# Reordering the chunk-level GLA work on the tensor engine: placement and timing of the diagonal scores, the key transposes and the state-update products in PSUM bank 7

A Trainium2 kernel in raw Bass, reviewed for correctness before it was run.

## The reference

~~~python
import jax, jax.numpy as jnp
from jax import lax
import numpy as np
D_MODEL = 1024
BATCH = 1
SEQ = 2048
DEPTH = 1
D_MIX = D_MODEL
GLA_HEADS = 4
GLA_DV = 128
GLA_DK = 64
GLA_KEY = GLA_HEADS * GLA_DK
GLA_VAL = GLA_HEADS * GLA_DV
GATE_RANK = 16
GATE_TAU = 16.0
CHUNK = 64
CONV_CH = D_MIX - GLA_VAL
CONV_GROUPS = 8
CONV_W = 31
D_FF = 4 * D_MODEL
EPS = 1e-6
OFF_Q = 0
OFF_K = OFF_Q + GLA_KEY
OFF_V = OFF_K + GLA_KEY
OFF_G = OFF_V + GLA_VAL
OFF_A = OFF_G + GLA_VAL
OFF_C = OFF_A + GATE_RANK
D_IN = OFF_C + 2 * CONV_CH
kernel_name = "hybrid_gla_conformer_conv_block"
def rmsnorm(x, g):
    xf = x.astype(jnp.float32)
    y = xf * lax.rsqrt(jnp.mean(xf * xf, axis=-1, keepdims=True) + EPS)
    return (y * g.astype(jnp.float32)).astype(x.dtype)
def gla_chunked(q, k, v, log_a):
    B, S, H, DK = q.shape
    DV = v.shape[-1]
    nc = S // CHUNK
    def to_chunks(t):
        return t.astype(jnp.float32).reshape(B, nc, CHUNK, H, t.shape[-1]).transpose(1, 0, 3, 2, 4)
    qc, kc, vc, ac = map(to_chunks, (q, k, v, log_a))
    bc = jnp.cumsum(ac, axis=3)
    causal = jnp.tril(jnp.ones((CHUNK, CHUNK), dtype=bool))
    def step(state, inp):
        qi, ki, vi, bi = inp
        o_inter = jnp.einsum('bhcd,bhde->bhce', qi * jnp.exp(bi), state)
        diff = bi[:, :, :, None, :] - bi[:, :, None, :, :]
        decay = jnp.exp(jnp.where(causal[:, :, None], diff, -jnp.inf))
        scores = jnp.einsum('bhid,bhjd,bhijd->bhij', qi, ki, decay)
        o_intra = jnp.einsum('bhij,bhje->bhie', scores, vi)
        b_last = bi[:, :, -1, :]
        k_dec = ki * jnp.exp(b_last[:, :, None, :] - bi)
        new_state = jnp.exp(b_last)[..., None] * state + jnp.einsum('bhcd,bhce->bhde', k_dec, vi)
        return new_state, o_inter + o_intra
    s0 = jnp.zeros((B, H, DK, DV), jnp.float32)
    _, o = lax.scan(step, s0, (qc, kc, vc, bc))
    return o.transpose(1, 0, 3, 2, 4).reshape(B, S, H, DV).astype(v.dtype)
def causal_depthwise_conv(u, w, b):
    u_pad = jnp.pad(u, ((0, 0), (CONV_W - 1, 0), (0, 0)))
    y = lax.conv_general_dilated(
        u_pad, w[:, None, :].astype(u.dtype), window_strides=(1,), padding='VALID',
        dimension_numbers=('NWC', 'WIO', 'NWC'), feature_group_count=u.shape[-1])
    return y + b.astype(u.dtype)
def channel_group_norm(u, g, b):
    B, S, C = u.shape
    uf = u.astype(jnp.float32).reshape(B, S, CONV_GROUPS, C // CONV_GROUPS)
    mu = jnp.mean(uf, axis=-1, keepdims=True)
    var = jnp.mean(jnp.square(uf - mu), axis=-1, keepdims=True)
    y = ((uf - mu) * lax.rsqrt(var + EPS)).reshape(B, S, C)
    return (y * g.astype(jnp.float32) + b.astype(jnp.float32)).astype(u.dtype)
def setup_inputs(seed: int = 0) -> dict:
    key = jax.random.key(seed)
    ks = jax.random.split(key, 16)
    f32 = jnp.float32
    nrm = lambda k, shape, s: jax.random.normal(k, shape, f32) * s
    return {
        "x": jax.random.normal(ks[0], (BATCH, SEQ, D_MODEL), f32),
        "norm1_g": 1.0 + nrm(ks[1], (DEPTH, D_MODEL), 0.02),
        "w_in": nrm(ks[2], (DEPTH, D_MODEL, D_IN), D_MODEL ** -0.5),
        "w_gate_up": nrm(ks[3], (DEPTH, GATE_RANK, GLA_KEY), GATE_RANK ** -0.5),
        "b_gate": nrm(ks[4], (DEPTH, GLA_KEY), 0.1),
        "gla_norm_g": 1.0 + nrm(ks[5], (DEPTH, GLA_DV), 0.02),
        "conv_w": nrm(ks[6], (DEPTH, CONV_W, CONV_CH), CONV_W ** -0.5),
        "conv_b": nrm(ks[7], (DEPTH, CONV_CH), 0.02),
        "conv_norm_g": 1.0 + nrm(ks[8], (DEPTH, CONV_CH), 0.02),
        "conv_norm_b": nrm(ks[9], (DEPTH, CONV_CH), 0.02),
        "w_out": nrm(ks[10], (DEPTH, D_MIX, D_MODEL), D_MIX ** -0.5),
        "norm2_g": 1.0 + nrm(ks[11], (DEPTH, D_MODEL), 0.02),
        "w_mlp_in": nrm(ks[12], (DEPTH, D_MODEL, D_FF), D_MODEL ** -0.5),
        "w_mlp_out": nrm(ks[13], (DEPTH, D_FF, D_MODEL), D_FF ** -0.5),
        "final_norm_g": 1.0 + nrm(ks[14], (D_MODEL,), 0.02),
    }
def reference(x, norm1_g, w_in, w_gate_up, b_gate, gla_norm_g, conv_w, conv_b,
              conv_norm_g, conv_norm_b, w_out, norm2_g, w_mlp_in, w_mlp_out,
              final_norm_g):
    B, S, _ = x.shape
    h = x
    for l in range(DEPTH):
        xn = rmsnorm(h, norm1_g[l])
        proj = jnp.einsum('bsd,de->bse', xn, w_in[l])
        q = proj[..., OFF_Q:OFF_K].reshape(B, S, GLA_HEADS, GLA_DK) * (GLA_DK ** -0.5)
        k = proj[..., OFF_K:OFF_V].reshape(B, S, GLA_HEADS, GLA_DK)
        v = proj[..., OFF_V:OFF_G].reshape(B, S, GLA_HEADS, GLA_DV)
        g = proj[..., OFF_G:OFF_A]
        z = proj[..., OFF_A:OFF_C]
        a_logit = jnp.einsum('bsr,rk->bsk', z, w_gate_up[l]) + b_gate[l]
        log_a = (jax.nn.log_sigmoid(a_logit.astype(jnp.float32)) / GATE_TAU).reshape(B, S, GLA_HEADS, GLA_DK)
        o_gla = gla_chunked(q, k, v, log_a)
        o_gla = rmsnorm(o_gla, gla_norm_g[l]).reshape(B, S, GLA_VAL) * jax.nn.silu(g)
        c_in = proj[..., OFF_C:OFF_C + CONV_CH]
        c_gate = proj[..., OFF_C + CONV_CH:D_IN]
        u = c_in * jax.nn.sigmoid(c_gate)
        u = causal_depthwise_conv(u, conv_w[l], conv_b[l])
        o_conv = jax.nn.silu(channel_group_norm(u, conv_norm_g[l], conv_norm_b[l]))
        mixed = jnp.concatenate([o_gla, o_conv], axis=-1)
        h = h + jnp.einsum('bse,ed->bsd', mixed, w_out[l])
        hn = rmsnorm(h, norm2_g[l])
        ff = jnp.square(jax.nn.relu(jnp.einsum('bsd,df->bsf', hn, w_mlp_in[l])))
        h = h + jnp.einsum('bsf,fd->bsd', ff, w_mlp_out[l])
    return rmsnorm(h, final_norm_g)
_drawn_inputs = setup_inputs
def setup_inputs(seed=0):
    import zlib
    import numpy as np
    out = dict(_drawn_inputs(seed))
    spreads = {}
    factors = {'norm1_g': 2.837,
     'b_gate': 3.227,
     'gla_norm_g': 6.154,
     'conv_b': 12.181,
     'conv_norm_g': 46.253,
     'conv_norm_b': 46.171,
     'norm2_g': 9.822,
     'final_norm_g': 8.237}
    for name, (base, spread) in spreads.items():
        noise = np.random.default_rng([zlib.crc32(name.encode()), seed]).standard_normal(out[name].shape)
        drawn = base * np.exp(spread * noise) if base else spread * noise
        out[name] = __import__('jax').numpy.asarray(drawn.astype(out[name].dtype))
    for name, factor in factors.items():
        out[name] = (out[name] * factor).astype(out[name].dtype)
    return out
~~~

## The kernel before

This version passed the check below.

Parts that the change does not touch are left out, as marked.

~~~python
import math
from contextlib import ExitStack
import concourse.bass as bass
from concourse import mybir
F32 = mybir.dt.float32
F32R = mybir.dt.float32r
BF16 = mybir.dt.bfloat16
I32 = mybir.dt.int32
ALU = mybir.AluOpType
ACT = mybir.ActivationFunctionType
P = 128
D_MODEL = 1024
SEQ = 2048
HEADS = 4
DV = 128
DK = 64
KEY = HEADS * DK
VAL = HEADS * DV
RANK = 16
TAU = 16.0
CONV_CH = D_MODEL - VAL
CONV_GROUP = CONV_CH // 8
TAPS = 31
HALO = TAPS - 1
D_FF = 4 * D_MODEL
EPS = 1e-6
OFF_Q = 0
OFF_K = OFF_Q + KEY
OFF_V = OFF_K + KEY
OFF_G = OFF_V + VAL
OFF_A = OFF_G + VAL
OFF_C = OFF_A + RANK
KT = D_MODEL // P
BLK = 512
NB = SEQ // BLK
TT = BLK // P
CT = CONV_CH // P
PAIRS = HEADS // 2
LEVELS = [64, 32, 16, 8, 4, 2, 1]
NL = len(LEVELS)
NE = NL + 2
Z_HI, Z_LO, Z_HI_AGAIN = (slice(i * 2 * RANK, (i + 1) * 2 * RANK) for i in range(3))
Z_ROWS = 3 * 2 * RANK
UNIT = 512
STAGES = 3
SLOTS = 4
CONV_UNITS = 2 * 2 * CT
FRONT_UNITS = CONV_UNITS + 2 * (KEY // P) * 2 + KT + 2 * HEADS
OUT_UNITS = 2 * KT
BLOCK_UNITS = FRONT_UNITS + OUT_UNITS
OUT_END = BLOCK_UNITS - CONV_UNITS
FIRST_UNITS = FRONT_UNITS + OUT_UNITS
HALF = 1024
NH = SEQ // HALF
HT = HALF // P
FC = 256
FT = FC // P
NF = D_FF // FC
UP = 2 * FT
NW = NH * NF
N_PLAIN = 1
NS = NW - N_PLAIN
TURN = NF - N_PLAIN
NQ = 7
RING = 4
UP_LEAD = 4
LEAD = 3
DOWN_RAW = 3
ND = NQ * NF
NT = 2 * TT
LAST_TILE_MAJOR = 3
# ... lines 72 to 75 left out
ALL_TAPS = TAPS * CT
PAIR_TAPS = 2 * TAPS
COLUMNS = ("conv_gate", "conv_in", "qk", "g")
COLUMN_HALVES = ("conv_gate_a", "conv_in_a", "qk_a", "g_a")
WEIGHT_STEPS = COLUMNS + COLUMN_HALVES + ("v", "out")
ORDER = [
# ... lines 82 to 238 left out
def hybrid_block(nc, x, norm1_g, w_in, w_gate_up, b_gate, gla_norm_g, conv_w, conv_b, conv_norm_g,
                 conv_norm_b, w_out, norm2_g, w_mlp_in, w_mlp_out, final_norm_g, out):
    with ExitStack() as ctx:
        place = {}
        def sb(name, shape, dt=F32):
            tile = ctx.enter_context(nc.sbuf_tensor(name, shape, dt))
# ... lines 245 to 249 left out
        def sem(name):
            return ctx.enter_context(nc.semaphore(name))
        h_dram = nc.dram_tensor("h_dram", [SEQ, D_MODEL], F32).ap()
# ... lines 253 to 284 left out
        w_kept = nc.dram_tensor("w_kept", [FIRST_UNITS, P, 2, UNIT], F32).ap()
# ... lines 286 to 311 left out
        KB = 1024
# ... lines 313 to 341 left out
        mul_kept = nc.dram_tensor("mul_kept", [len(PRE_LOW), P, 4, 512], F32).ap()
# ... lines 343 to 348 left out
        f_kept = nc.dram_tensor("f_kept", [NQ, NF, P, NH, 512], F32).ap()
# ... lines 350 to 353 left out
        DOWN_AT = (("o_sb", 0), ("o_sb", 12 * KB), ("wt", 0), ("mix_hi", 0))
# ... lines 355 to 361 left out
        acc = ctx.enter_context(nc.psum_tensor("acc", [P, 8, 512], F32))
# ... lines 363 to 393 left out
        v_pe = sem("v_pe")
        v_ld = [sem(f"v_ld{k}") for k in range(KT)]
        v_hi_ok = sem("v_hi_ok")
        v_lo_ok = sem("v_lo_ok")
        v_st = sem("v_st")
        v_first = sem("v_first")
        v_ok = sem("v_ok")
        silu_ok = sem("silu_ok")
        tap_ok = sem("tap_ok")
        cn_mean_pe, cn_dev, cn_sq, cn_var_pe, cn_ln, cn_rs, cn_n, cn_f, cn_hi, cn_lo = (
            sem(n) for n in ("cn_mean_pe", "cn_dev", "cn_sq", "cn_var_pe", "cn_ln", "cn_rs", "cn_n",
                             "cn_f", "cn_hi", "cn_lo"))
        gn_sq, gn_sum_pe, gn_ln, gn_rs, gn_n, gn_f, gn_hi, gn_lo = (
            sem(n) for n in ("gn_sq", "gn_sum_pe", "gn_ln", "gn_rs", "gn_n", "gn_f", "gn_hi", "gn_lo"))
        gn_sq_lo, cn_part_hi, cn_part_lo = (sem(n) for n in ("gn_sq_lo", "cn_part_hi", "cn_part_lo"))
        expo_ok = sem("expo_ok")
        fac_ok = sem("fac_ok")
        ke_ok = sem("ke_ok")
        qe_ok = sem("qe_ok")
        score_pe = sem("score_pe")
        kT_pe = sem("kT_pe")
        kT_ok = sem("kT_ok")
        probs_ok = sem("probs_ok")
        o_pe = sem("o_pe")
        o_ok = sem("o_ok")
        upd_pe = sem("upd_pe")
        state_ok = sem("state_ok")
        out_pe = sem("out_pe")
        res_ld = [sem(f"res_ld{i}") for i in range(2)]
        g2_ld = sem("g2_ld")
        gf_ld = sem("gf_ld")
        m_ld = [sem(f"m_ld{i}") for i in range(2)]
        hn_ld = sem("hn_ld")
        sq_ok = sem("sq_ok")
        rs_ok = sem("rs_ok")
        hn_ok = sem("hn_ok")
        tr_pe = sem("tr_pe")
        tr_ok = sem("tr_ok")
        up_hi_ok = sem("up_hi_ok")
        up_lo_ok = sem("up_lo_ok")
        up_pe = sem("up_pe")
        relu_ok = sem("relu_ok")
        f_ok = [sem(f"f_ok{i}") for i in range(UP)]
# ... lines 437 to 468 left out
        PROGRAM = mixer_steps()
        LAST_UNIT = NB * BLOCK_UNITS - KT
# ... lines 471 to 509 left out
        H_BLOCK = dict(h11=h11_first, h12=h12_first, h21=h21, h22=h22)
# ... lines 511 to 516 left out
        LOWS = 2 * TT
# ... lines 518 to 572 left out
        UNITS = sources([step for step, _ in PROGRAM])
# ... lines 574 to 576 left out
        KEPT_AT = {}
# ... lines 578 to 580 left out
        FIRSTS = sorted(KEPT_AT.values())
# ... lines 582 to 828 left out
        def _(pool):
            n_made = [0]
            def mk(ins):
                n_made[0] += 1
                ins.then_inc(made, 1)
            mk(nc.gpsimd.memset(ident[:, :], 0.0))
            mk(nc.gpsimd.memset(neg_half[:, :], -0.5))
            mk(nc.gpsimd.memset(eps_col[:, :], EPS))
            pool.wait_ge(made, n_made[0])
            mk(nc.gpsimd.affine_select(out=ident[:, :], in_=ident[:, :], compare_op=ALU.not_equal, fill=1.0,
                                       base=0, pattern=[[-1, P]], channel_multiplier=1))
            assert n_made[0] == MADE_IDENT
            def make_plain():
                mk(nc.gpsimd.memset(one_col[:, :], 1.0))
                mk(nc.gpsimd.memset(mean_dv[:, :], 1.0 / DV))
                mk(nc.gpsimd.memset(mean_grp[:, :], 0.0))
                mk(nc.gpsimd.memset(lvl_mask[:, :, :], 1.0))
                mk(nc.gpsimd.memset(head_cols[:, :], 0.0))
                mk(nc.gpsimd.memset(u_sb[:, :, BLK:BLK + HALO], 0.0))
                mk(nc.gpsimd.memset(state[:, :, :], 0.0))
# ... lines 849 to 852 left out
            def make_columns():
                pool.wait_ge(made, n_made[0])
                for i in range(2):
                    mk(nc.gpsimd.memset(head_cols[i * DK:(i + 1) * DK, i:i + 1], 1.0))
                for g in range(P // CONV_GROUP):
                    r = slice(g * CONV_GROUP, (g + 1) * CONV_GROUP)
                    mk(nc.gpsimd.memset(mean_grp[r, r], 1.0 / CONV_GROUP))
                    pool.wait_ge(made, n_made[0])
# ... lines 861 to 869 left out
                                               pattern=[[-2 * s * slope, n], [0, s]], channel_multiplier=slope))
            def split_lo(n):
                i, slot = nth_new(n), n % SLOTS
                pool.wait_ge(w_hi_ok, i + 1)
                nc.gpsimd.tensor_tensor(w_lo[:, slot, :], w_raw[:, i % STAGES, :], w_hi[:, slot, :].bitcast(F32),
                                        ALU.subtract).then_inc(w_lo_ok, 1)
            def split_next(b, i):
                if is_new(base(b) + i + SLOTS):
                    split_lo(base(b) + i + SLOTS)
            def x_rs(b, t):
                pool.wait_ge(x_ssq, b * TT + t + 1)
                nc.gpsimd.tensor_tensor(rstd[:, t:t + 1], ssq[:, t:t + 1], eps_col[:, :], ALU.add).then_inc(x_rstd, 1)
                pool.wait_ge(x_rstd, (b * TT + t) * 2 + 1)
                nc.gpsimd.tensor_tensor(rstd[:, t:t + 1], rstd[:, t:t + 1], neg_half[:, :], ALU.pow).then_inc(x_rstd, 1)
            def decayed_begin(b, c, t):
                pool.wait_ge(fac_ok, b * TT + c + 1)
                if c == 0:
                    pool.wait_ge(qk_ok, b * 4 + 4)
                if c > 0 or not first(b):
                    pool.wait_ge(score_pe, (b * TT + c) * PARTS)
                    pool.wait_ge(kT_pe, b * TT + c)
                    pool.wait_ge(qe_ok, (b * TT + c) * 2)
                if c > 1:
                    pool.wait_ge(o_pe, b * TT + c - 1)
                elif not first(b):
                    pool.wait_ge(o_pe, b * TT + c - 1)
                nc.gpsimd.tensor_tensor(k_end[:, :, :], k_sb[:, :, t], fac[:, NL, :, :], ALU.mult)
                nc.gpsimd.tensor_tensor(q_in[:, c % 2, :, :], q_sb[:, :, t], fac[:, NL + 1, :, :], ALU.mult)
                nc.gpsimd.tensor_tensor(qk[:, :, :], q_sb[:, :, t], k_sb[:, :, t], ALU.mult)
            def nat_rstd(n):
                pool.wait_ge(sq_ok, n + 1)
                nc.gpsimd.tensor_tensor(m_rstd[:, n:n + 1], m_ssq[:, n:n + 1], eps_col[:, :], ALU.add).then_inc(rs_ok, 1)
                pool.wait_ge(rs_ok, 2 * n + 1)
                nc.gpsimd.tensor_tensor(m_rstd[:, n:n + 1], m_rstd[:, n:n + 1], neg_half[:, :], ALU.pow).then_inc(rs_ok, 1)
            def plain_low(w, i):
                pool.wait_ge(up_hi_ok, w * FT + i + 1)
                nc.gpsimd.tensor_tensor(blocks(up_lo[:, i, :]), raw_w[w % 2][:, :, i * P:(i + 1) * P],
                                        blocks(up_hi[:, i, :].bitcast(F32)), ALU.subtract).then_inc(up_lo_ok, 1)
            def f_sum(w, p):
                a, b, op, out = {7: (F21, F22, ALU.subtract, f_tile[:, F21, :]), 1: (F11, F22, ALU.add, f_sum1[:, :]),
                                 6: (F12, F11, ALU.subtract, f_tile[:, F12, :])}[p]
                pool.wait_ge(f_ok[a], w + 1)
                pool.wait_ge(f_ok[b], w + 1)
                if p == 1:
                    pool.wait_ge(cum_ok, NB * PAIRS * TT)
                    wait(pool, f_st[1], w * 16)
                nc.gpsimd.tensor_tensor(out, f_tile[:, a, :], f_tile[:, b, :], op).then_inc(f_sum_ok, 1)
# ... lines 917 to 1056 left out
        def _(act):
# ... lines 1058 to 1068 left out
            def x_sq(b, t):
# ... lines 1070 to 1074 left out
                if b >= NB:
                    act.wait_ge(gate_pe, NB * PAIRS)
                nc.scalar.activation((junk if b < NB else m_junk)[:, :], x_tile(b, t), ACT.Square, scale=D_MODEL ** -0.5,
                                     accum_out=ssq[:, t:t + 1]).then_inc(x_ssq, 1)
# ... lines 1079 to 1098 left out
            def plain_split(w, i):
                act.wait_ge(m_ld[w % 2], (w // 2 + 1) * 16)
                if w == 0 and i == 0:
                    act.wait_ge(ke_ok, NB * TT)
                    act.wait_ge(kT_pe, NB * TT)
                nc.scalar.activation(blocks(up_hi[:, i, :]), raw_w[w % 2][:, :, i * P:(i + 1) * P],
                                     ACT.Copy).then_inc(up_hi_ok, 1)
# ... lines 1106 to 1294 left out
            def do(step, b):
                name = step[0]
                if name == "conv_gate":
# ... lines 1298 to 1301 left out
                    elif not first(m):
                        act.wait_ge(cum_ok, m * PAIRS * TT)
                    nc.scalar.activation(sig[:, j % 2, :], acc[:, CONV_BANK[0], :], ACT.Sigmoid).then_inc(csig_ok, 1)
                elif name == "make_wz":
# ... lines 1306 to 1309 left out
                elif name == "z":
                    act.wait_ge(z_pe, b + 1)
                    act.wait_ge(u_ok, (b + 1) * 2 * CT)
                    if not first(b):
                        act.wait_ge(gate_pe, b * PAIRS)
                    for r in (Z_HI, Z_HI_AGAIN):
                        nc.scalar.activation(z_parts[r, :], acc[0:2 * RANK, 0, :], ACT.Copy).then_inc(z_ok, 1)
                elif name == "gate":
                    j = step[1]
                    act.wait_ge(gate_pe, b * PAIRS + j + 1)
                    nc.scalar.activation(log1p_t[:, j, :], acc[:, 0, :], ACT.Abs,
                                         bias=bg_col[:, j:j + 1]).then_inc(gate_act, 1)
# ... lines 1322 to 1327 left out
                elif name == "qk":
# ... lines 1329 to 1333 left out
                    nc.scalar.activation(dst, acc[:, qk_bank(b, j), :], ACT.Copy,
                                         scale=DK ** -0.5 if j < PAIRS else 1.0).then_inc(qk_ok, 1)
                elif name == "v_done":
                    if not first(b):
                        act.wait_ge(upd_pe, b * TT)
                    for t in range(TT):
                        if t < TT - 1:
                            act.wait_ge(v_pe, (b - 1) * (TT - 1) + t + 1)
                        else:
                            act.wait_ge(w_used, base(b) + step[1] + 1)
                        nc.scalar.activation(v_sb[:, t, :], acc[:, V_BANK[t], :], ACT.Copy).then_inc(v_ok, 1)
                elif name == "g":
                    j = step[1]
# ... lines 1347 to 1362 left out
                elif name == "gla_factors":
                    c = step[1]
                    act.wait_ge(expo_ok, b * TT + c + 1)
                    if c > 1 or not first(b):
                        act.wait_ge(state_ok, (b * TT + c - 1) * HEADS)
                    nc.scalar.activation(decay[:, c % 2, :], cum[:, :, (c + 1) * P - 1], ACT.Exp, scale=1.0 / TAU)
                    nc.scalar.activation(fac[:, 0:NL + 1, :, :], fac[:, 0:NL + 1, :, :], ACT.Exp, scale=1.0 / TAU)
# ... lines 1370 to 1380 left out
                elif name == "gla_scores" and step[2] == 0:
                    c = step[1]
                    act.wait_ge(kT_pe, b * TT + c + 1)
                    if c > 0 or not first(b):
                        act.wait_ge(upd_pe, b * TT + c)
                    nc.scalar.activation(k_endT[:, :, :], acc[:, 7, 0:KEY].rearrange("p (a c) -> p a c", c=P),
                                         ACT.Copy).then_inc(kT_ok, 1)
                elif name == "gla_out":
                    c = step[1]
# ... lines 1390 to 1392 left out
                    for i in range(2):
                        heads = o_sb[:, i:HEADS:2, c * P:(c + 1) * P]
                        ins = nc.scalar.activation(heads, acc[:, O_BANK[i], 0:KEY].rearrange("p (a c) -> p a c", c=P), ACT.Copy)
                    ins.then_inc(o_ok, 1)
                elif name == "cn_mean":
                    if first(b) and step[1] == 0:
# ... lines 1399 to 1437 left out
                elif name == "gn_square":
                    act.wait_ge(ke_ok, (b + 1) * TT)
                    act.wait_ge(o_ok, (b + 1) * TT)
                    if first(b):
                        act.wait_ge(v_st, 2 * KT * 16)
# ... lines 1443 to 1470 left out
            def v_out(t):
                act.wait_ge(v_first, t + 1)
                nc.scalar.activation(v_sb[:, t, :], acc[:, FIRST_V_BANK[t], :], ACT.Copy).then_inc(v_ok, 1)
            x_sq(0, 0)
            v_split(0)
# ... lines 1476 to 1499 left out
        def _(dve):
# ... lines 1501 to 1536 left out
            def xt_low(b, t, halves=range(2)):
                if b > NB and t == 0:
                    dve.wait_ge(state_ok, NB * TT * HEADS)
                for g in halves:
                    dve.wait_ge(xt_hi_ok, b * 2 * TT + 2 * t + g + 1)
# ... lines 1542 to 1821 left out
            def do(step, b):
# ... lines 1823 to 1855 left out
                elif name == "decay":
                    dve.wait_ge(gate_act, b * 4 + 4)
                    dve.wait_ge(gate_min, (b + 1) * PAIRS)
                    for j in range(PAIRS):
                        for c in range(TT):
                            t = slice(c * P, (c + 1) * P)
                            nc.vector.tensor_tensor_scan(cum[:, j, t], cum[:, j, t], log1p_t[:, j, t], 0.0,
                                                         ALU.add, ALU.subtract).then_inc(cum_ok, 1)
# ... lines 1864 to 1901 left out
                elif name == "gla_expo":
                    c = step[1]
                    if c == 0:
                        dve.wait_ge(cum_ok, (b + 1) * 2 * TT)
                        if not first(b):
                            dve.wait_ge(gn_n, b * HEADS)
                    if c > 0 or not first(b):
                        dve.wait_ge(ke_ok, b * TT + c)
                    cc = cum[:, :, c * P:(c + 1) * P]
                    for lv, s in enumerate(LEVELS):
                        n = P // (2 * s)
                        c5 = cc.rearrange("p a (n h s) -> p a n h s", h=2, s=s)
                        f5 = fac[:, lv, :, :].rearrange("p a (n h s) -> p a n h s", h=2, s=s)
                        ref = c5[:, :, :, 0, s - 1:s].broadcast_to([P, PAIRS, n, s])
                        nc.vector.tensor_tensor(f5[:, :, :, 0, :], ref, c5[:, :, :, 0, :], ALU.subtract)
                        nc.vector.tensor_tensor(f5[:, :, :, 1, :], c5[:, :, :, 1, :], ref, ALU.subtract)
                    nc.vector.tensor_tensor(fac[:, NL, :, :], cc[:, :, P - 1:P].broadcast_to([P, PAIRS, P]), cc,
                                            ALU.subtract).then_inc(expo_ok, 1)
                elif name == "gla_select":
                    c, part = step[1:]
                    dve.wait_ge(score_pe, (b * TT + c) * PARTS + part // 2 + 1)
                    if part == 0 and c == 0 and first(b):
                        dve.wait_ge(made, MADE)
                    if part == 0 and (c > 0 or not first(b)):
                        dve.wait_ge(o_pe, b * TT + c)
                    for i in range(SELECT_STEPS[part][0], SELECT_STEPS[part][1]):
                        if (b * TT + c) * SELECTS + i > 0:
                            dve.wait_ge(probs_ok, (b * TT + c) * SELECTS + i)
                        if i == 0:
                            select_far()
                        elif i < NL - 1:
                            select_level(i)
                        elif i < NL + 1:
                            select_pairs(i - NL + 1)
                        else:
                            dve.wait_ge(kT_ok, b * TT + c + 1)
                            diag = acc[:, 7, KEY:KEY + HEADS].unsqueeze(2).broadcast_to([P, HEADS, P])
                            nc.vector.copy_predicated(probs[:, :, :],
                                                      ident[:, :].bitcast(I32).unsqueeze(1).broadcast_to([P, HEADS, P]),
                                                      diag).then_inc(probs_ok, 1)
                elif name == "gla_out":
                    c = step[1]
                    dve.wait_ge(upd_pe, b * TT + c + 1)
                    dve.wait_ge(o_ok, b * TT + c + 1)
                    if c > 0 or not first(b):
                        dve.wait_ge(state_ok, (b * TT + c) * HEADS)
                    for h in range(HEADS):
                        a, r = h // 2, slice(h % 2 * DK, h % 2 * DK + DK)
                        nc.vector.scalar_tensor_tensor(out=state[r, h, :], in0=state[r, h, :],
                                                       scalar=decay[r, c % 2, a:a + 1],
                                                       in1=acc[r, 7, KEY + a * DV:KEY + (a + 1) * DV],
                                                       op0=ALU.mult, op1=ALU.add).then_inc(state_ok, 1)
                elif name == "cn_mean":
                    for j in pair(step):
                        dve.wait_ge(cn_mean_pe, b * CT + j + 1)
                        nc.vector.tensor_tensor(y_sb[:, j, :], y_sb[:, j, :], acc[:, cn_bank(b, j), :],
                                                ALU.subtract).then_inc(cn_dev, 1)
                    for j in pair(step) if b == NB - 1 and step[1] == 1 else ():
# ... lines 1960 to 2001 left out
            down_pass()
        @block.tensor
        def _(pe):
            pe.wait_ge(made, MADE_IDENT)
            def mean_of(out, ones, i):
                nc.tensor.matmul(out, ones[:, :], mix_hi[:, i, :], start=True, stop=False)
                return nc.tensor.matmul(out, ones[:, :], mix_lo[:, i, :], start=False, stop=True)
            def x_tr(b, t):
                if b > 0 or t > 0:
                    pe.wait_ge(x_norm, b * TT + t + 1)
                free_banks_x(b, t)
# ... lines 2013 to 2021 left out
            def free_banks_x(m, t):
                if m > NB:
                    pe.wait_ge(*((sum_ok, (NB - 1) * LOWS) if t == 0 else (low_ok, m * LOWS + 2 * t)))
                elif t == 0 and not first(m):
                    pe.wait_ge(v_ok, m * TT)
                    if m > 1:
                        pe.wait_ge(cn_ln, (m - 1) * CT + 2)
# ... lines 2029 to 2166 left out
            def do(step, b):
# ... lines 2168 to 2174 left out
                elif name == "conv_gate_a":
                    m, j = b + 1, step[1]
                    if j == 0:
                        pe.wait_ge(low_ok, (m + 1) * LOWS - 1)
                        if m == 0:
                            pe.wait_ge(v_ok, 1)
                        elif not first(b):
                            pe.wait_ge(sum_ok, b * LOWS - TT + 1 + OUT_BANK[1].index(CONV_BANK[0]))
# ... lines 2183 to 2185 left out
                elif name == "conv_in_a":
# ... lines 2187 to 2189 left out
                    elif m == 0:
                        pe.wait_ge(v_ok, 2)
                    elif not first(b):
                        pe.wait_ge(sum_ok, b * LOWS - TT + 1 + OUT_BANK[1].index(CONV_BANK[1]))
# ... lines 2194 to 2204 left out
                elif name == "gate":
# ... lines 2206 to 2208 left out
                    else:
                        pe.wait_ge(gate_min, b * PAIRS + j)
                    nc.tensor.matmul(acc[:, 0, :], w_up[0:Z_ROWS, j * P:(j + 1) * P], z_parts[0:Z_ROWS, :], start=True,
                                     stop=True).then_inc(gate_pe, 1)
                elif name == "qk_a":
                    j = step[1]
                    if j == 0:
                        pe.wait_ge(u_ok, (b + 1) * 2 * CT)
                    elif j == 3:
                        pe.wait_ge(gate_min, (b + 1) * PAIRS)
                    elif first(b):
                        pe.wait_ge(v_ok, TT)
                    else:
                        pe.wait_ge(qk_ok, b * 4 + j)
# ... lines 2223 to 2241 left out
                elif name == "g_a":
# ... lines 2243 to 2245 left out
                    elif j < 2:
                        pe.wait_ge(v_ok, b * TT + j + 1)
                    else:
                        pe.wait_ge(silu_ok, b * HEADS + j - 1)
# ... lines 2250 to 2256 left out
                elif name == "out":
# ... lines 2258 to 2272 left out
                    for t in range(TT):
                        c = slice(t * P, (t + 1) * P)
                        out = acc[:, out_bank(b, half, t), :]
                        if k == 0 and t == 2 and b < NB:
                            pe.wait_ge(low_ok, (b + 1) * LOWS + (half + 1) * TT)
                        nc.tensor.matmul(out, mix_hi[:, k, c], w_hi[:, slot, :], start=(k == 0), stop=False)
                        nc.tensor.matmul(out, mix_hi[:, k, c], w_lo[:, slot, :], start=False, stop=False)
                        ins = nc.tensor.matmul(out, mix_lo[:, k, c], w_hi[:, slot, :], start=False, stop=(k == KT - 1))
                        if t == TT - 1:
                            ins.then_inc(w_used, 1)
                        elif k == KT - 1:
                            ins.then_inc(out_pe, 1)
                elif name == "cn_mean":
                    if step[1] == 0:
                        pe.wait_ge(tap_ok, b * ALL_TAPS + PAIR_TAPS)
                    if step[1] == 0 and not first(b):
                        pe.wait_ge(v_ok, (b + 1) * TT)
                    else:
                        if not first(b):
# ... lines 2292 to 2296 left out
                    for j in pair(step):
                        if step[1] == 0:
                            nc.tensor.matmul(acc[:, cn_bank(b, j), :], mean_grp[:, :], y_sb[:, j, :], start=True,
                                             stop=True).then_inc(cn_mean_pe, 1)
                        else:
                            pe.wait_ge(cn_part_lo, b * CT + j - 1)
                            mean_of(acc[:, cn_bank(b, j), :], mean_grp_r, HEADS + j).then_inc(cn_mean_pe, 1)
                elif name == "cn_var":
                    pe.wait_ge(cn_dev, b * CT + 2 * step[1] + 2)
                    for j in pair(step):
                        if step[1] == 0:
                            pe.wait_ge(cn_sq, b * CT + j + 1)
                            nc.tensor.matmul(acc[:, cn_bank(b, j), :], mean_grp[:, :], cn_work(j), start=True,
                                             stop=True).then_inc(cn_var_pe, 1)
                        else:
                            pe.wait_ge(cn_part_lo, b * CT + j + 1)
                            mean_of(acc[:, cn_bank(b, j), :], mean_grp_r, HEADS + j).then_inc(cn_var_pe, 1)
                elif name == "gla_scores":
                    c, part = step[1:]
                    if part == 0:
                        pe.wait_ge(qe_ok, (b * TT + c + 1) * 2)
                        if c > 0 or not first(b):
                            pe.wait_ge(o_ok, b * TT + c)
                    if c == 0 and part == 0:
                        if first(b):
                            pe.wait_ge(made, MADE)
                        else:
                            pe.wait_ge(gn_ln, b * HEADS)
                    else:
                        pe.wait_ge(probs_ok, (b * TT + c) * SELECTS + SCORE_LEVELS[part][0])
                    for lv in SCORE_LEVELS[part]:
                        for a in range(PAIRS):
                            if lv == 0:
                                at = KEY + a * P
                                ins = nc.tensor.matmul(acc[0:DK, S_BANK, at:at + P], ke[:, lv, a, 0:DK],
                                                       qe_head[:, lv, a, :, :].rearrange("p h c -> p (h c)"),
                                                       start=True, stop=True)
                                continue
                            for g in range(2):
                                r = slice(g * DK, g * DK + DK)
                                at = (SCORE_AT[lv] + g) % 4 * P + a * DK
                                ins = nc.tensor.matmul(acc[r, S_BANK, at:at + DK], ke[:, lv, a, r],
                                                       qe_head[:, lv, a, :, g * DK // 2:(g + 1) * DK // 2],
                                                       start=True, stop=True)
                    ins.then_inc(score_pe, 1)
                    if part == 0:
                        if c > 0 or not first(b):
                            pe.wait_ge(state_ok, (b * TT + c) * HEADS)
                            pe.wait_ge(kT_ok, b * TT + c)
                        for a in range(PAIRS):
                            for g in range(2):
                                r = slice(g * DK, g * DK + DK)
                                nc.tensor.matmul(acc[r, 7, KEY + 2 * a:KEY + 2 * a + 2], qk[:, a, r],
                                                 head_cols[:, :], start=True, stop=True)
                        for i in range(PAIRS):
                            ins = nc.tensor.transpose(acc[:, 7, i * P:(i + 1) * P], k_end[:, i, :], ident[:, :])
                        ins.then_inc(kT_pe, 1)
                elif name == "gla_out":
                    c = step[1]
                    if c == 0:
                        pe.wait_ge(v_ok, (b + 1) * TT)
                    if c > 0 or not first(b):
                        pe.wait_ge(o_ok, b * TT + c)
                    pe.wait_ge(probs_ok, (b * TT + c + 1) * SELECTS)
                    pe.wait_ge(kT_ok, b * TT + c + 1)
                    for h in range(HEADS):
                        a, r = h // 2, slice(h % 2 * DK, h % 2 * DK + DK)
                        ins = nc.tensor.matmul(acc[r, 7, KEY + a * DV:KEY + (a + 1) * DV], k_endT[:, a, r],
                                               v_sb[:, c, h * DV:(h + 1) * DV], start=True, stop=True)
                    ins.then_inc(upd_pe, 1)
                    for h in range(HEADS):
                        a, r = h // 2, slice(h % 2 * DK, h % 2 * DK + DK)
                        nc.tensor.matmul(acc[:, O_BANK[h % 2], a * P:(a + 1) * P], state[r, h, :], q_in[r, c % 2, a, :],
                                         start=(a == 0), stop=False, skip_group_check=(a > 0))
                    for h in range(HEADS):
                        a = h // 2
                        ins = nc.tensor.matmul(acc[:, O_BANK[h % 2], a * P:(a + 1) * P], v_sb[:, c, h * DV:(h + 1) * DV],
                                               probs[:, h, :], start=False, stop=True, skip_group_check=(a > 0))
                    ins.then_inc(o_pe, 1)
                elif name == "gn_sum":
                    pe.wait_ge(o_ok, (b + 1) * TT)
                    pe.wait_ge(state_ok, (b + 1) * TT * HEADS)
                    for h in pair(step):
                        if b < NB - 1:
                            pe.wait_ge(gn_sq_lo, b * HEADS + h + 1)
                        else:
                            pe.wait_ge(gn_sq, 2 * b * HEADS + h + 1)
                        if h >= 2:
                            pe.wait_ge(gn_ln, b * HEADS + h - 1)
                        if b < NB - 1:
                            mean_of(acc[:, GN_BANK[h], :], mean_dv_r, h).then_inc(gn_sum_pe, 1)
                        else:
                            nc.tensor.matmul(acc[:, GN_BANK[h], :], mean_dv[:, :], gn_r[:, h, :], start=True,
                                             stop=True).then_inc(gn_sum_pe, 1)
            def v_parts(k):
                if k in V_ON_DVE:
# ... lines 2393 to 2395 left out
            def v_part(t, ks):
                for k in ks:
                    v_parts(k)
                    c = slice(t * P, (t + 1) * P)
                    ins = three_products(nc, acc[:, FIRST_V_BANK[t], :], xT_hi[:, k, c], xT_lo[:, k, c],
                                         mix_hi[:, k, :], mix_lo[:, k, :], k == 0, k == KT - 1)
                if KT - 1 in ks:
                    ins.then_inc(v_first, 1)
            for n in range(WARM_UPS):
                nc.tensor.transpose(acc[:, 7, n % 4 * P:n % 4 * P + P], ident[:, :], ident[:, :])
            x_tr(0, 0)
            pe.wait_ge(low_ok, 1)
# ... lines 2408 to 2426 left out
CONSTS = 16 * (1 + Z_ROWS // RANK + 4 + 1)
V_ON_DVE = (2, 3, 4, 5, 6, 7)
WARM_UPS = 22
MADE_IDENT = 4
MADE_PLAIN = MADE_IDENT + 8
MADE = 17 + P // CONV_GROUP + 1 + 2 * NL
QK_BANK = [1, 1, 1, 0]
FIRST_QK_BANK = [1, 4, 5, 0]
G_BANK = [4, 5, 4, 5]
X_BANKS = [(0, 1), (4, 5), (0, 1), (4, 5)]
OUT_BANK = [(0, 1, 4, 5), (0, 1, 4, 5)]
CONV_BANK = (0, 1)
Y_BANK = (3, 6)
S_BANK = 2
O_BANK = (2, 7)
LAST_OUT_BANK = [(2, 7, 3, 6), (4, 5, 0, 1)]
FIRST_UP = [(0, 0), (1, 0), (0, 1), (1, 1)]
FIRST_UP_BANK = (0, 1, 4, 5)
UP_PRODUCTS = (2, 3, 1, 6, 4, 5, 7)
FIRST_PRODUCTS = (2, 5, 4, 7, 1, 3, 6)
UP_SUM = {2: ((1, 0), (1, 1), ALU.add), 1: ((0, 0), (1, 1), ALU.add), 6: ((1, 0), (0, 0), ALU.subtract),
          5: ((0, 0), (0, 1), ALU.add), 7: ((0, 1), (1, 1), ALU.subtract)}
UP_SINGLE = {3: (0, 0), 4: (1, 1)}
FIRST_BANK = (2, 3, 2, 6, 7, 3, 7)
UP_BANK = (2, 3, 6, 7, 2, 3, 6)
PLAIN_UP = [[(0, 0), (1, 0), (0, 1), (1, 1)]]
PLAIN_UP_BANK = [(0, 1, 4, 5)]
F11, F12, F21, F22 = range(4)
F_SUMS = (7, 1, 6)
F_SUM_AT = (0, 1, 2)
TR_BANKS = [(0, 1), (4, 5)]
MUL_SUM = {1: ("h11", "h22", ALU.add), 3: ("h12", "h22", ALU.subtract), 6: ("h11", "h12", ALU.add),
           4: ("h21", "h11", ALU.subtract), 7: ("h21", "h22", ALU.add)}
MUL_SUM_AGAIN = (6, 4)
MUL_FIRST = (4, 7, 1, 6, 3)
HI_FIRST = (4, 7, 1, 3, 6)
MUL_LO_FIRST = {4: 1, 7: 2, 1: 3, 3: 4, 6: 5}
PRE_LOW = (2, 5, 3, 7)
PRE_HI_AT = ((9, 4), (10, 1), (10, 4), (11, 1), (11, 4), (12, 1), (12, 4), (13, 0))
PRE_LO_AT = ((9, 5), (10, 2), (10, 5), (11, 2), (11, 5), (12, 2), (12, 5), (13, 1))
PRE_SUM_AT = ((10, 3), (11, 0), (11, 3), (12, 0), (13, 4), (13, 6))
MUL_AGAIN = (2, 3, 1, 6, 5, 4, 7)
MUL_SPLIT_AT = ((-1, 0), (-1, 1), (-1, 2), (-1, 4), (-1, 6), (0, 0), (0, 1))
ADD_AGAIN_AT = {6: (-1, 3), 4: (-1, 6)}
LOW_AGAIN_AT = {1: (-1, 4), 6: (-1, 6), 4: (0, 0)}
MUL_LO_AGAIN = {1: 6, 6: 7, 4: 8}
END_ADD_AT = (1, 3, 6)
END_LOW_AT = (2, 4)
DOWN_PRODUCTS = (2, 3, 4, 5, 1, 7, 6)
ROWS_ORDER = (1, 3, 0, 2)
ROWS_AT = (6, 8, 10, 12, 21, 23, 25, 27)
DOWN_BANK = (0, 1, 4, 5, 7, 2, 3, 6)
DOWN_W_SUM = {3: (0, 512, ALU.subtract), 4: (512, 0, ALU.subtract), 1: (0, 512, ALU.add), 7: (0, 512, ALU.add),
              6: (0, 512, ALU.add)}
DOWN_INTO = {2: (1, 0), 3: (0, 1), 4: (0, 0), 5: (0, 1), 1: (0, 0), 7: (0, 0), 6: (1, 1)}
DOWN_INTO_2 = {2: (1, 1, ALU.subtract), 3: (1, 1, ALU.add), 4: (1, 0, ALU.add), 5: (0, 0, ALU.subtract),
               1: (1, 1, ALU.add)}
V_BANK = [4, 5, 1, 0]
FIRST_X_BANKS = [(2, 3), (6, 7), (2, 3), (6, 7)]
FIRST_V_STORE = 8
FIRST_V_BANK = [0, 1, 4, 5]
GN_BANK = [2, 7, 2, 7]
PARTS = 2
SCORE_LEVELS = ((0, 1, 2), (3, 4, 5, 6))
SCORE_AT = (2, 0, 1, 0, 1, 2, 3)
SELECTS = NL + 2
SELECT_STEPS = ((0, 2), (2, 3), (3, 5), (5, 9))
_INS = ["x", "norm1_g", "w_in", "w_gate_up", "b_gate", "gla_norm_g", "conv_w", "conv_b", "conv_norm_g",
        "conv_norm_b", "w_out", "norm2_g", "w_mlp_in", "w_mlp_out", "final_norm_g"]
_PER_CHANNEL = ["b_gate", "gla_norm_g", "conv_w", "conv_b", "conv_norm_g", "conv_norm_b"]
def kernel(**inputs):
# ... lines 2498 to 2502 left out
    for name in _INS:
# ... lines 2504 to 2510 left out
        args.append(nc.dram_tensor(f"in_{name}", a.shape, mybir.dt.from_np(a.dtype), kind="ExternalInput").ap())
    out = nc.dram_tensor("out_h", [SEQ, D_MODEL], F32, kind="ExternalOutput").ap()
# ... lines 2513 to 2516 left out
~~~

## The change

The change takes tensor-engine work off the path between the last score selection of a chunk and its output. The key transposes are issued straight after the first part of the scores, without waiting for the previous chunk's state update. The diagonal scores and the state-update products move into the second part of the scores, so they run while the vector engine is still selecting. The diagonal moves to columns 0 to 3 of bank 7, which are free once the transposed keys have been copied out, and gets its own semaphore `diag_pe`.

~~~diff
--- before.py
+++ after.py
@@ -411,8 +411,9 @@
         ke_ok = sem("ke_ok")
         qe_ok = sem("qe_ok")
         score_pe = sem("score_pe")
         kT_pe = sem("kT_pe")
+        diag_pe = sem("diag_pe")
         kT_ok = sem("kT_ok")
         probs_ok = sem("probs_ok")
         o_pe = sem("o_pe")
         o_ok = sem("o_ok")
@@ -887,8 +888,9 @@
                     pool.wait_ge(qk_ok, b * 4 + 4)
                 if c > 0 or not first(b):
                     pool.wait_ge(score_pe, (b * TT + c) * PARTS)
                     pool.wait_ge(kT_pe, b * TT + c)
+                    pool.wait_ge(diag_pe, b * TT + c)
                     pool.wait_ge(qe_ok, (b * TT + c) * 2)
                 if c > 1:
                     pool.wait_ge(o_pe, b * TT + c - 1)
                 elif not first(b):
@@ -1933,10 +1935,10 @@
                             select_level(i)
                         elif i < NL + 1:
                             select_pairs(i - NL + 1)
                         else:
-                            dve.wait_ge(kT_ok, b * TT + c + 1)
-                            diag = acc[:, 7, KEY:KEY + HEADS].unsqueeze(2).broadcast_to([P, HEADS, P])
+                            dve.wait_ge(diag_pe, b * TT + c + 1)
+                            diag = acc[:, 7, 0:HEADS].unsqueeze(2).broadcast_to([P, HEADS, P])
                             nc.vector.copy_predicated(probs[:, :, :],
                                                       ident[:, :].bitcast(I32).unsqueeze(1).broadcast_to([P, HEADS, P]),
                                                       diag).then_inc(probs_ok, 1)
                 elif name == "gla_out":
@@ -2339,32 +2341,31 @@
                                                        qe_head[:, lv, a, :, g * DK // 2:(g + 1) * DK // 2],
                                                        start=True, stop=True)
                     ins.then_inc(score_pe, 1)
                     if part == 0:
-                        if c > 0 or not first(b):
-                            pe.wait_ge(state_ok, (b * TT + c) * HEADS)
-                            pe.wait_ge(kT_ok, b * TT + c)
+                        for i in range(PAIRS):
+                            ins = nc.tensor.transpose(acc[:, 7, i * P:(i + 1) * P], k_end[:, i, :], ident[:, :])
+                        ins.then_inc(kT_pe, 1)
+                    else:
+                        pe.wait_ge(kT_ok, b * TT + c + 1)
                         for a in range(PAIRS):
                             for g in range(2):
                                 r = slice(g * DK, g * DK + DK)
-                                nc.tensor.matmul(acc[r, 7, KEY + 2 * a:KEY + 2 * a + 2], qk[:, a, r],
-                                                 head_cols[:, :], start=True, stop=True)
-                        for i in range(PAIRS):
-                            ins = nc.tensor.transpose(acc[:, 7, i * P:(i + 1) * P], k_end[:, i, :], ident[:, :])
-                        ins.then_inc(kT_pe, 1)
+                                ins = nc.tensor.matmul(acc[r, 7, 2 * a:2 * a + 2], qk[:, a, r],
+                                                       head_cols[:, :], start=True, stop=True)
+                        ins.then_inc(diag_pe, 1)
+                        if c == 0:
+                            pe.wait_ge(v_ok, (b + 1) * TT)
+                        if c > 0 or not first(b):
+                            pe.wait_ge(state_ok, (b * TT + c) * HEADS)
+                        for h in range(HEADS):
+                            a, r = h // 2, slice(h % 2 * DK, h % 2 * DK + DK)
+                            ins = nc.tensor.matmul(acc[r, 7, KEY + a * DV:KEY + (a + 1) * DV], k_endT[:, a, r],
+                                                   v_sb[:, c, h * DV:(h + 1) * DV], start=True, stop=True)
+                        ins.then_inc(upd_pe, 1)
                 elif name == "gla_out":
                     c = step[1]
-                    if c == 0:
-                        pe.wait_ge(v_ok, (b + 1) * TT)
-                    if c > 0 or not first(b):
-                        pe.wait_ge(o_ok, b * TT + c)
                     pe.wait_ge(probs_ok, (b * TT + c + 1) * SELECTS)
-                    pe.wait_ge(kT_ok, b * TT + c + 1)
-                    for h in range(HEADS):
-                        a, r = h // 2, slice(h % 2 * DK, h % 2 * DK + DK)
-                        ins = nc.tensor.matmul(acc[r, 7, KEY + a * DV:KEY + (a + 1) * DV], k_endT[:, a, r],
-                                               v_sb[:, c, h * DV:(h + 1) * DV], start=True, stop=True)
-                    ins.then_inc(upd_pe, 1)
                     for h in range(HEADS):
                         a, r = h // 2, slice(h % 2 * DK, h % 2 * DK + DK)
                         nc.tensor.matmul(acc[:, O_BANK[h % 2], a * P:(a + 1) * P], state[r, h, :], q_in[r, c % 2, a, :],
                                          start=(a == 0), stop=False, skip_group_check=(a > 0))
~~~

## The check

The check is the build for the chip, then a run in the instruction-level simulator with its race detector on. The run must end, and the outputs must be finite and agree with the reference within bounds. The ways it can end:

A. it passes
B. a data race: two accesses to the same memory (SBUF, PSUM or DRAM) that nothing orders, a PSUM bank conflict among them
C. a semaphore race: a wait that different increments can meet, or an increment or clear that is not ordered with a wait and can change what the wait sees
D. deadlock or hang: instructions wait on each other for ever, whether the build finds the cycle, the simulator stops, or the run times out
E. NaN or inf turns up in an output or on the way
F. wrong values: finite, but they differ from the reference by more than the check allows
G. a read of memory that was never written or still holds another tile's data, or an access out of bounds
H. the build refuses the kernel: no space, an operand or instruction that the hardware rules do not allow, or a check of the builder such as low-precision accumulation
I. the chip stops the program with an error

## The review, before the run

**Bank 7, by bytes.** Columns 0:256 hold in turn the transposed keys, the diagonal and the odd-head output. Columns 256:512 hold the state-update products.
- Transposes of chunk c overwrite the output of c-1. `pe.wait_ge(o_ok, b * TT + c)` in part 0 orders this.
- The diagonal overwrites the transposed keys after `pe.wait_ge(kT_ok, b * TT + c + 1)`.
- The output overwrites the diagonal after `pe.wait_ge(probs_ok, (b * TT + c + 1) * SELECTS)`, and the diagonal is the ninth of nine selects.
- The update products overwrite those of c-1 after `pe.wait_ge(state_ok, (b * TT + c) * HEADS)`.

No bytes overlap without an order.

**Bank 7, by bank.** The Trainium skill's PSUM page says two engines must not touch the same bank and quadrant at once, even at different columns. The old code kept to this everywhere that is shown:
- The diagonal read waited for `kT_ok`, although `kT_pe` would have been enough for the data. That kept it apart from ScalarE's copy.
- The state update waits for `o_ok`, although `o_pe` would protect `state`. That keeps it off bank 7 while the output is written and copied.
- The PE waited for `state_ok` before it touched bank 7 for the next chunk.

The new code drops this in two places.

1. After `ins.then_inc(diag_pe, 1)` the PE goes straight on to four matmuls into `acc[r, 7, KEY + a * DV:...]`. Its only waits are `v_ok` (c = 0) and `state_ok` of the previous chunk. VectorE needs only `diag_pe` before `copy_predicated` reads `acc[:, 7, 0:HEADS]` on all 128 partitions. Nothing orders that read against the four writes. With c = 1 in block 0, `diag_pe` = 2 releases the read, while the writes need only `state_ok` ≥ 4, which comes from chunk 0. Selects 3 to 7 may delay the read until the writes have finished, but that is timing and not order.

2. For c > 0 the transposes of chunk c now need only `qe_ok`, `o_ok`, `probs_ok` and score matmuls into bank 2. VectorE's `scalar_tensor_tensor` for c-1 is released by the same `o_ok` and reads bank 7 columns 256:512. `state_ok` now comes only in part 1. `qe_ok` does not visibly close this: `gla_factors` waits for `state_ok` only up to c-2, and `decay` has two slots so that it can run ahead. ScalarE's key copy can also meet these VectorE reads.

**`qk` reuse.** The diagonal matmuls read `qk` after `kT_pe` now. `decayed_begin` gained `diag_pe`, so the Pool write is safe. `plain_split` still uses `act.wait_ge(kT_pe, NB * TT)` as its release. If `up_hi` overlays `qk`, that wait no longer covers the reads, unless ScalarE has already passed `gla_out`. The placement is not shown.

**Counts.** `diag_pe` rises once per chunk, 16 in all. VectorE waits for b*TT+c+1 and Pool for b*TT+c. `upd_pe` and `kT_pe` still rise once per chunk.

**Waits in a circle.** Part 1 needs `kT_ok`, which needs the key copy, which needs `kT_pe` from part 0 and `upd_pe` of c-1. All of these are earlier on the PE. The `v_ok` wait moved from `gla_out` to part 1 of chunk 0. It would hang if the v products came between those steps in the unseen `ORDER`. `g_a` waits for `v_ok`, which suggests that v comes early.

**`k_endT` and `v_sb`.** `k_endT` is overwritten only after `upd_pe`, which still follows its last read. For `v_sb`, `upd_pe` already came before the output matmuls in the old version, so the protection against those reads is no weaker.

**Written-bits.** Diagonal and update matmuls use `start=True, stop=True`, with no group open in bank 7. The output group opens later with `start=(a == 0)`, as before.

**Numerics.** Operands and formulas are unchanged.

The place that deserves the least trust is the diagonal read of bank 7 beside the update matmuls, followed by the transposes beside the state update. A detector that counts accesses by bank reports both. One that counts bytes only would let them through.

A 22%, B 67%, C 1%, D 5%, E 1%, F 2%, G 1%, H 1%, I 0%

Forecast: B

## The result

The version failed with a data race.

~~~text
PsumBankConflict: PSUM bank conflict (core 0): DVE READ(acc) and the earlier PE WRITE(acc) both use PSUM bank 7, partitions 0-31, and nothing orders them: the earlier instruction is PE instruction #619 and engine DVE is only synchronized with PE instructions through #616. Two engines may not access one 2048-byte PSUM bank within the same 32-partition quadrant at the same time, reads included and whether or not their bytes overlap (here partitions 0-63 on PE and 0-127 on DVE): the bank is one single-ported RAM per partition and the hardware does not arbitrate. On trn2 the NEFF runs to completion and NRT reports TRAINIUM_NC_ERROR_TYPE_PSUM_COLLISION (NRT_EXEC_COMPLETED_WITH_ERR, code 1004), a colliding read can return corrupted data and a colliding Activation or DVE write is mostly dropped; measured for every pairing of a PE write, an Activation read or write and a DVE read or write in one block, clean across quadrants and across banks. Order the two with a semaphore wait, or put them on different banks. (neuron-cc's scheduler fences such pairs, in a pass concourse does not run; Tile serializes the accesses to each PSUM bank.)
Prior Instruction I-12000 :  PE Matmult out=[dt.float32@acc_set+3968:[[4096, 64], [1, 128]]] in=[dt.float32@v_sb_set+256:[[2048, 128], [1, 128]], dt.float32@k_endT_set+128:[[256, 128], [1, 64]]] start_tensor_calc=True stop_tensor_calc=True tile_size=(128, 64) tile_position=(0, 0) 
Current Instruction I-6638 : DVE CopyPredicated wait:S[diag_pe]>=1 out=[dt.float32@probs_set:[[512, 128], [1, 512]]] in=[dt.int32@ident_set:[[128, 128], [0, 4], [1, 128]], dt.float32@acc_set+3584:[[4096, 128], [1, 4], [0, 128]]]  update:S[probs_ok]++1
~~~

## The repair

A later version passed the same check. Against the failing version:

~~~diff
--- before.py
+++ after.py
@@ -406,19 +406,18 @@
         gn_sq, gn_sum_pe, gn_ln, gn_rs, gn_n, gn_f, gn_hi, gn_lo = (
             sem(n) for n in ("gn_sq", "gn_sum_pe", "gn_ln", "gn_rs", "gn_n", "gn_f", "gn_hi", "gn_lo"))
         gn_sq_lo, cn_part_hi, cn_part_lo = (sem(n) for n in ("gn_sq_lo", "cn_part_hi", "cn_part_lo"))
         expo_ok = sem("expo_ok")
         fac_ok = sem("fac_ok")
         ke_ok = sem("ke_ok")
         qe_ok = sem("qe_ok")
         score_pe = sem("score_pe")
         kT_pe = sem("kT_pe")
-        diag_pe = sem("diag_pe")
         kT_ok = sem("kT_ok")
         probs_ok = sem("probs_ok")
         o_pe = sem("o_pe")
         o_ok = sem("o_ok")
         upd_pe = sem("upd_pe")
         state_ok = sem("state_ok")
         out_pe = sem("out_pe")
         res_ld = [sem(f"res_ld{i}") for i in range(2)]
         g2_ld = sem("g2_ld")
@@ -883,19 +882,19 @@
                 pool.wait_ge(x_rstd, (b * TT + t) * 2 + 1)
                 nc.gpsimd.tensor_tensor(rstd[:, t:t + 1], rstd[:, t:t + 1], neg_half[:, :], ALU.pow).then_inc(x_rstd, 1)
             def decayed_begin(b, c, t):
                 pool.wait_ge(fac_ok, b * TT + c + 1)
                 if c == 0:
                     pool.wait_ge(qk_ok, b * 4 + 4)
                 if c > 0 or not first(b):
                     pool.wait_ge(score_pe, (b * TT + c) * PARTS)
                     pool.wait_ge(kT_pe, b * TT + c)
-                    pool.wait_ge(diag_pe, b * TT + c)
+                    pool.wait_ge(upd_pe, b * TT + c)
                     pool.wait_ge(qe_ok, (b * TT + c) * 2)
                 if c > 1:
                     pool.wait_ge(o_pe, b * TT + c - 1)
                 elif not first(b):
                     pool.wait_ge(o_pe, b * TT + c - 1)
                 nc.gpsimd.tensor_tensor(k_end[:, :, :], k_sb[:, :, t], fac[:, NL, :, :], ALU.mult)
                 nc.gpsimd.tensor_tensor(q_in[:, c % 2, :, :], q_sb[:, :, t], fac[:, NL + 1, :, :], ALU.mult)
                 nc.gpsimd.tensor_tensor(qk[:, :, :], q_sb[:, :, t], k_sb[:, :, t], ALU.mult)
             def nat_rstd(n):
@@ -1930,19 +1929,19 @@
                         if (b * TT + c) * SELECTS + i > 0:
                             dve.wait_ge(probs_ok, (b * TT + c) * SELECTS + i)
                         if i == 0:
                             select_far()
                         elif i < NL - 1:
                             select_level(i)
                         elif i < NL + 1:
                             select_pairs(i - NL + 1)
                         else:
-                            dve.wait_ge(diag_pe, b * TT + c + 1)
+                            dve.wait_ge(upd_pe, b * TT + c + 1)
                             diag = acc[:, 7, 0:HEADS].unsqueeze(2).broadcast_to([P, HEADS, P])
                             nc.vector.copy_predicated(probs[:, :, :],
                                                       ident[:, :].bitcast(I32).unsqueeze(1).broadcast_to([P, HEADS, P]),
                                                       diag).then_inc(probs_ok, 1)
                 elif name == "gla_out":
                     c = step[1]
                     dve.wait_ge(upd_pe, b * TT + c + 1)
                     dve.wait_ge(o_ok, b * TT + c + 1)
                     if c > 0 or not first(b):
@@ -2336,33 +2335,32 @@
                                 continue
                             for g in range(2):
                                 r = slice(g * DK, g * DK + DK)
                                 at = (SCORE_AT[lv] + g) % 4 * P + a * DK
                                 ins = nc.tensor.matmul(acc[r, S_BANK, at:at + DK], ke[:, lv, a, r],
                                                        qe_head[:, lv, a, :, g * DK // 2:(g + 1) * DK // 2],
                                                        start=True, stop=True)
                     ins.then_inc(score_pe, 1)
                     if part == 0:
+                        if c > 0 or not first(b):
+                            pe.wait_ge(state_ok, (b * TT + c) * HEADS)
                         for i in range(PAIRS):
                             ins = nc.tensor.transpose(acc[:, 7, i * P:(i + 1) * P], k_end[:, i, :], ident[:, :])
                         ins.then_inc(kT_pe, 1)
                     else:
                         pe.wait_ge(kT_ok, b * TT + c + 1)
                         for a in range(PAIRS):
                             for g in range(2):
                                 r = slice(g * DK, g * DK + DK)
-                                ins = nc.tensor.matmul(acc[r, 7, 2 * a:2 * a + 2], qk[:, a, r],
-                                                       head_cols[:, :], start=True, stop=True)
-                        ins.then_inc(diag_pe, 1)
+                                nc.tensor.matmul(acc[r, 7, 2 * a:2 * a + 2], qk[:, a, r],
+                                                 head_cols[:, :], start=True, stop=True)
                         if c == 0:
                             pe.wait_ge(v_ok, (b + 1) * TT)
-                        if c > 0 or not first(b):
-                            pe.wait_ge(state_ok, (b * TT + c) * HEADS)
                         for h in range(HEADS):
                             a, r = h // 2, slice(h % 2 * DK, h % 2 * DK + DK)
                             ins = nc.tensor.matmul(acc[r, 7, KEY + a * DV:KEY + (a + 1) * DV], k_endT[:, a, r],
                                                    v_sb[:, c, h * DV:(h + 1) * DV], start=True, stop=True)
                         ins.then_inc(upd_pe, 1)
                 elif name == "gla_out":
                     c = step[1]
                     pe.wait_ge(probs_ok, (b * TT + c + 1) * SELECTS)
                     for h in range(HEADS):
~~~

## Which parts matter

Each of these was run through the same check:

- only the part of the repair at lines 892 to 892 (from `pool.wait_ge(diag_pe, b * TT + c)`) of the failing version: failed with a data race, as before
- only the part of the repair at lines 1939 to 1939 (from `dve.wait_ge(diag_pe, b * TT + c + 1)`) of the failing version: failed with a data race ("PsumBankConflict: PSUM bank conflict (core 0): PE WRITE(acc) and the earlier DVE READ(acc) both use PSUM bank 7, partitions 0-31, and nothing orders them: the earlier instruction is DVE instruction #186 and engine PE is only synchronized with DVE instructions through #171. Two engines may not access one 2048-byte PSUM bank within the same 32-partition quadrant at the same time, reads included and whether or not their bytes overlap (here partitions 0-63 on DVE and 0-127 on PE): the bank is one single-ported RAM per partition and the hardware does not arbi")
- only the part of the repair at lines 2345 to 2345 (from `for i in range(PAIRS):`) of the failing version: failed with a data race, as before
- only the part of the repair at lines 2353 to 2359 (from `ins = nc.tensor.matmul(acc[r, 7, 2 * a:2 * a + 2], qk[:, a, r],`) of the failing version: deadlocked ("DeadlockException: Deadlock detected! / simulate(): machine quiescent with 54 timeline(s) still parked — deadlock: /   core 0 I-12044: parked on DeviceAcquire { device: Engine { engine: PE, component: WAIT_STAGE }, role: OTHER, parts: DeviceParts { mask: 65535, mode: 0 } }")
- the repair without its part at lines 415 to 415 (from `diag_pe = sem("diag_pe")`) of the failing version: passed the check
- the repair without its part at lines 2345 to 2345 (from `for i in range(PAIRS):`) of the failing version: failed with a data race ("PsumBankConflict: PSUM bank conflict (core 0): PE WRITE(acc) and the earlier DVE READ(acc) both use PSUM bank 7, partitions 0-31, and nothing orders them: the earlier instruction is DVE instruction #186 and engine PE is only synchronized with DVE instructions through #171. Two engines may not access one 2048-byte PSUM bank within the same 32-partition quadrant at the same time, reads included and whether or not their bytes overlap (here partitions 0-63 on DVE and 0-127 on PE): the bank is one single-ported RAM per partition and the hardware does not arbi")

## Why

The fault is a pair of accesses to PSUM bank 7 with nothing to order them.

In part 1 of the scores the PE writes the diagonal and signals with `ins.then_inc(diag_pe, 1)`. It then continues with four state-update matmuls into `acc[r, 7, KEY + a * DV:KEY + (a + 1) * DV]`. VectorE's last select waits with `dve.wait_ge(diag_pe, b * TT + c + 1)` and reads `acc[:, 7, 0:HEADS]` on all partitions. Before the change, the update matmuls followed `pe.wait_ge(probs_ok, (b * TT + c + 1) * SELECTS)`, so the diagonal had been read already. The move took them out from behind that wait.

The message fits in numbers. The VectorE wait is `S[diag_pe]>=1`, so b*TT + c = 0: chunk 0 of block 0.
- The PE output starts at 3968 = 7*512 + 256 + 128, so a = 1.
- Partitions 0-63 make it h = 2, and the `v_sb` offset of 256 = 2*DV agrees.
- Instruction #619 is three past #616. If #616 is the diagonal matmul that raises `diag_pe`, then h = 0, 1, 2 are #617 to #619.

The read starts at 3584 and spans four columns, so the bytes are disjoint. The conflict is over the bank.

A second conflict sits behind the first. The change dropped the `state_ok` wait in front of the transposes. VectorE's `scalar_tensor_tensor` for one chunk reads bank 7, columns 256:512, once `upd_pe` and `o_ok` allow. The PE may start the next chunk's transposes into bank 7 after the same `o_ok`.

The run with only the line 1939 part shows this one. There a PE write on partitions 0-127 meets an earlier VectorE read on 0-63, the shape of a state update for an even head. The repair without its line 2345 part stops with the same message.

Two parts of the repair remove the races.
- Line 1939 makes the diagonal read wait for `upd_pe`. The update matmuls raise it after the diagonal matmuls in PE order, and the next PE writes to bank 7 wait for `probs_ok`.
- Line 2345 puts `pe.wait_ge(state_ok, (b * TT + c) * HEADS)` back in front of the transposes.

Both are cures: they order the real instructions, and the full repair passes. The price is part of the overlap, since transposes wait for the previous state update again and the diagonal select waits for the update products.

The other parts are not the cure.
- Line 892 alone leaves the same data race. It keeps Pool's overwrite of `qk` ordered once `diag_pe` is gone.
- Line 415 is tidying; the repair passes without it.
- Lines 2353 to 2359 drop the increment of `diag_pe` and a `state_ok` wait that line 2345 replaces. Applied alone they deadlock, because the waits at lines 892 and 1939 remain and no instruction raises `diag_pe`.

Lines 1939 and 2345 together, with `diag_pe` kept for Pool, should be enough. That is not run.

The evidence does not settle which state update, or which chunk, the second message names. It also does not show whether ScalarE's key copy would have met a VectorE read.

## On a chip

Yes, if the accesses meet in time: the Trainium skill's PSUM page says the hardware does not arbitrate two engines on one bank and quadrant. The run then ends with status 1004, and a colliding read mostly returns wrong data, which here could put wrong diagonal scores into `probs` or a wrong update into `state`. No run on a chip is shown, so whether these instructions really overlap there is open.

## The review in hindsight

The review forecast B and named both conflicts. The step that decided it was separating order by bytes from order by bank: after "No bytes overlap without an order" it went through the same bank again. It found "Nothing orders that read against the four writes", and it put aside the thought that selects 3 to 7 delay the read as "timing and not order".

Its second place, the transposes against the previous chunk's state update, is what the run with only line 1939 stopped on. The doubt that `qe_ok` "does not visibly close this" held.

Its example used c = 1. The tool stopped already at chunk 0, where the only wait between the diagonal matmuls and the update matmuls is the one on `v_ok`. That does not affect the argument.

The suspicion about `plain_split` and `kT_pe` was left open. The passing repair does not touch that wait, so it was not a fault the check sees.

## What to carry to other kernels

When matmuls move to an earlier place in the PE stream, list the waits they used to stand behind and ask which other engine's access to the same PSUM bank each wait kept apart. Disjoint columns do not help: order is needed per bank and 32-partition quadrant, reads included. A semaphore raised in the middle of a run of PE writes to one bank can release a reader into the rest of that run, so check whether the reader should wait for the last of them instead, and what holds back the PE's next write to that bank until the read is done. After one conflict is closed, check the bank's other accesses, since the first report can hide a second.
